# Reordered load/store schedule, split load of x group 6, and a re-cut final store shared between the SP and ACT queues

A Trainium2 kernel in Tile, reviewed for correctness before it was run.

## The reference

~~~python
import numpy as np
def setup_inputs():
    batch, m, k, n = 16, 512, 1024, 768
    return {
        "x": np.random.randn(batch, m, k).astype(np.float32),
        "weight": np.random.randn(k, n).astype(np.float32),
        "bias": np.random.randn(n).astype(np.float32),
        "residual": np.random.randn(batch, m, n).astype(np.float32),
    }
def reference(x: np.ndarray, weight: np.ndarray, bias: np.ndarray,
              residual: np.ndarray) -> np.ndarray:
    return (np.matmul(x, weight) + bias + residual).astype(np.float32)
import numpy as _np_drawn
_drawn = setup_inputs
def setup_inputs():
    _np_drawn.random.seed(127224572)
    return _drawn()
~~~

## The kernel before

This version passed the check below.

~~~python
from contextlib import ExitStack
import concourse.bass as bass
import concourse.tile as tile
from concourse import mybir
from concourse._compat import with_exitstack
FP32 = mybir.dt.float32
BF16 = mybir.dt.bfloat16
U32 = mybir.dt.uint32
ALU = mybir.AluOpType
P = 128
Q = 32
G = 8
B = 4
ORDER = ("x0a bias w x0b r0 x1a x1b r1 x2 r2 x3 r3 x4 st0 "
         "st1 r4 x5 r5 x6 st2 x7 r6 st3 r7 st4+ st6 st7a st7b st7c").split()
PARTS = {"": (0, 8), "a": (0, 4), "b": (4, 8)}
LAST_PARTS = {"a": (0, 3), "b": (3, 6), "c": (6, 8)}
SPLIT = "st7a"
APART, STEP = 16, 4
def shares(name):
    if name != SPLIT:
        return [slice(0, P)]
    return [slice(APART, P)] + [slice(m, APART, STEP) for m in range(STEP)]
@with_exitstack
def kernel_body(
    ctx: ExitStack,
    tc: tile.TileContext,
    x: bass.AP,
    weight: bass.AP,
    bias: bass.AP,
    residual: bass.AP,
    out: bass.AP,
):
    nc = tc.nc
    stored = ctx.enter_context(nc.semaphore("st"))
    late = 16 * sum(len(shares(name)) for name in ORDER if name[:2] == "st" and int(name[2]) > 2)
    nc.scalar.sem_inc(stored, late)
    with tc.tile_critical(name="all", no_gpsimd_drain=True):
        emit(nc, ctx, x, weight, bias, residual, out, stored, late)
    nc.sync.wait_ge(stored, late)
def emit(nc, es, x, weight, bias, residual, out, stored, late):
    x2d = x.flatten_outer_dims()
    res2d = residual.flatten_outer_dims()
    out2d = out.flatten_outer_dims()
    M, K = x2d.shape
    N = weight.shape[1]
    R = K // P
    KH = K // 2
    n_sub = M // P
    n_grp = n_sub // G
    n_bat = n_sub // B
    chunks = [(0, 512), (512, N - 512)]
    sp, act, dve, pool, pe = nc.sync, nc.scalar, nc.vector, nc.gpsimd, nc.tensor
    def sbuf(name, shape, dtype):
        return es.enter_context(nc.sbuf_tensor(name, shape, dtype))
    R_SLOT, X_SLOT = G * N, G * K
    X1, X0 = 4 * R_SLOT, 4 * R_SLOT + X_SLOT
    data = sbuf("data", [P, X0 + X_SLOT], FP32)
    w_sb = sbuf("w_sb", [P, R, N], BF16)
    bias_rows = sbuf("bias_rows", [P, N], FP32)
    bias_bc = sbuf("bias_bc", [P, N], FP32)
    xb = sbuf("xb", [P, 2, B, R // 2, 2 * Q, 2], BF16)
    warm = sbuf("warm", [P, 1], FP32)
    tq = sbuf("tq", [P, B, R // 2, 2, Q], U32)
    xt = sbuf("xt", [P, 2, B, R // 2, P], U32)
    po = es.enter_context(nc.psum_tensor("po", [P, 4, 1024], FP32))
    sems = {"st": stored}
    def sem(name):
        if name not in sems:
            sems[name] = es.enter_context(nc.semaphore(name))
        return sems[name]
    def wait(eng, name, value):
        eng.wait_ge(sem(name), value)
    class Rising:
        def __init__(self, eng, name, first, step):
            self.eng, self.name, self.step = eng, name, step
            self.reg = eng.alloc_register(f"r_{name}")
            eng.reg_mov(self.reg, first)
        def wait(self):
            self.eng.wait_ge(sem(self.name), self.reg)
            self.eng.reg_add(self.reg, self.reg, self.step)
    EV0, TM0 = 2, 1
    def group(ap, g):
        return ap[g * G * P:(g + 1) * G * P, :].rearrange("(p j) k -> p j k", p=P)
    def span(start, size):
        return data[:, start:start + size] if isinstance(start, int) else data[:, bass.ds(start, size)]
    def x_home(g):
        return X0 - (g % 2) * X_SLOT
    def x_rows(start, j, n):
        return span(start + j * K, n * K).rearrange("p (t k) -> p t k", k=K)
    def r_home(g):
        return (g % 4) * R_SLOT + ((g + 1) // n_grp) * (X0 - 3 * R_SLOT)
    def r_rows(start, j, n):
        return span(start + j * N, n * N).rearrange("p (j n) -> p j n", n=N)
    w_stage = span(3 * R_SLOT, R * N).rearrange("p (r n) -> p r n", n=N)
    w_rows = weight.rearrange("(p r) n -> p r n", p=P)
    def xb_words(c):
        return xb[:, c].rearrange("p t j a r -> p (t j a r)").bitcast(U32).rearrange(
            "p (t j q a) -> p t j q a", t=B, j=R // 2, q=2)
    def cast_x(start, half, c):
        part = x_rows(start, half * B, B)[:, :, c * KH:(c + 1) * KH]
        act.copy(out=xb[:, c],
                 in_=part.rearrange("p t (a j r) -> p t j a r", j=R // 2, r=2)).then_inc(sem("cast"), 1)
    def move_blocks(half, q):
        for m in range(P // Q):
            act.copy(out=xt[q * Q:(q + 1) * Q, half, :, :, m * Q:(m + 1) * Q],
                     in_=tq[m * Q:(m + 1) * Q, :, :, q]).then_inc(sem("mv"), 1)
    act.sem_inc(stored, -late)
    act.copy(out=warm[:], in_=nc.const_aps.tensor(0.0, [P, 1], FP32))
    xa, xo = Rising(act, "xa", 16, 16), Rising(act, "xb", 16, 16)
    tm, tqs = Rising(act, "tm", 1, 1), Rising(act, "tq", 1, 1)
    x_start, x_step = act.alloc_register("x_start"), act.alloc_register("x_step")
    act.reg_mov(x_start, X0)
    act.reg_mov(x_step, -X_SLOT)
    start = bass.RuntimeValue.of_register_unchecked(x_start, min_val=X1, max_val=X0)
    with act.Fori(0, n_grp):
        for half, loaded in ((0, xa), (1, xo)):
            loaded.wait()
            cast_x(start, half, 0)
            tm.wait()
            cast_x(start, half, 1)
            tqs.wait()
            for q in (0, 1):
                move_blocks(half, q)
        act.reg_add(x_start, x_start, x_step)
        act.reg_mul(x_step, x_step, -1)
    def transpose_blocks():
        dve.transpose(out=tq[:], in_=xb_words(0)).then_inc(sem("tq"), 1)
    def transpose_and_move(half):
        for q in (2, 3):
            words = xb_words(1)[:, :, :, q % 2]
            for m in range(P // Q):
                ins = dve.transpose(out=xt[q * Q:(q + 1) * Q, half, :, :, m * Q:(m + 1) * Q],
                                    in_=words[m * Q:(m + 1) * Q])
        ins.then_inc(sem("tm"), 1)
    def evacuate(home, j, n):
        rt = r_rows(home, j, n)
        dve.tensor_add(out=rt, in0=po[:, j % 4:j % 4 + n, :N], in1=rt).then_inc(sem("ev"), 1)
    dve.memset(bias_rows[:], 0.0).then_inc(sem("ev"), EV0)
    dve.sem_inc(sem("tm"), TM0)
    wait(dve, "bias", 16)
    dve.stream_shuffle(out=bias_bc[:], in_=bias_rows[:], mask=[0] * 32).then_inc(sem("bb"), 1)
    cast, pt, res = Rising(dve, "cast", 1, 1), Rising(dve, "pt", 2, 2), Rising(dve, "r", 16, 16)
    h_reg, h_tmp = dve.alloc_register("home"), dve.alloc_register("home_tmp")
    home = bass.RuntimeValue.of_register_unchecked(h_reg, min_val=0, max_val=X0)
    dve.reg_mov(h_reg, 0)
    with dve.Fori(0, n_grp) as g:
        for half in (0, 1):
            cast.wait()
            transpose_blocks()
            cast.wait()
            transpose_and_move(half)
            if half == 0:
                with dve.If(g > 0):
                    for j in (4, 6):
                        pt.wait()
                        evacuate(home, j, 2)
            else:
                res.wait()
                dve.reg_alu(h_reg, g, 4, ALU.python_mod)
                dve.reg_mul(h_reg, h_reg, R_SLOT)
                dve.reg_add(h_tmp, g, 1)
                dve.reg_alu(h_tmp, h_tmp, n_grp, ALU.python_divide)
                dve.reg_mul(h_tmp, h_tmp, X0 - 3 * R_SLOT)
                dve.reg_add(h_reg, h_reg, h_tmp)
                for j in (0, 2):
                    pt.wait()
                    evacuate(home, j, 2)
    last = r_home(n_grp - 1)
    wait(dve, "pt", n_sub - 2)
    evacuate(last, 4, 2)
    wait(dve, "add", 29)
    for j in (6, 7):
        wait(dve, "pt", n_sub - G + 1 + j)
        evacuate(last, j, 1)
    ev_end = EV0 + n_sub // 2 + 1
    for h in (0, 1):
        part = slice(h * (R // 2), (h + 1) * (R // 2))
        wait(pool, "w", 16)
        pool.tensor_copy(out=w_sb[:, part, :], in_=w_stage[:, part, :]).then_inc(sem("wc"), 1)
    wait(pool, "bb", 1)
    def add_bias(t):
        rt = r_rows(r_home(t // G), t % G, 2)
        pool.tensor_add(out=rt, in0=rt,
                        in1=bias_bc[:, None, :].to_broadcast((P, 2, N))).then_inc(sem("add"), 1)
    adds = 0
    added = {}
    for t in range(0, n_sub - 2, 2):
        wait(pool, "ev", EV0 + t // 2 + 1)
        add_bias(t)
        adds += 1
        added[t + 1] = adds
        if t == n_sub - G - 2:
            wait(pool, "r", 16 * n_grp)
            add_bias(n_sub - 2)
            adds += 1
            assert adds == 29
    landed = {}
    def load_into(name):
        before = landed.get(name, 0)
        landed[name] = before + 16
        if before:
            wait(sp, name, before)
        return name
    for name in ORDER:
        into = name
        if name == "bias":
            wait(sp, "ev", EV0)
            src, dst = bias[None, :].to_broadcast((P // Q, N)), bias_rows[0:P:Q, :]
        elif name[0] == "w":
            src, dst = w_rows, w_stage
        elif name[0] == "x":
            g, part = int(name[1]), name[2:]
            j0, j1 = PARTS[part]
            if g > 1 and part != "b":
                wait(sp, "cast", 2 * (2 * g - 2))
            if g == 3:
                wait(sp, "wc", 2)
                whole = 16 * sum(n[0] == "x" and len(n) == 2 and int(n[1]) < n_grp - 1 for n in ORDER)
                sp.sem_inc(sem("xb"), whole)
                landed["xb"] += whole
            into = load_into("xb" if part == "b" else "xa")
            src, dst = group(x2d, g)[:, j0:j1, :], x_rows(x_home(g), j0, j1 - j0)
        elif name[0] == "r":
            g = int(name[1])
            if g == n_grp - 1:
                wait(sp, "cast", 2 * (2 * g))
                if f"x{g}" in ORDER:
                    sp.sem_inc(sem("xb"), 16)
            elif g > 3:
                wait(sp, f"st{g - 4}", 16)
            into = load_into("r")
            src, dst = group(res2d, g), r_rows(r_home(g), 0, G)
        else:
            g, part = int(name[2]), name[3:]
            n = 2 if part == "+" else 1
            j0, j1 = (LAST_PARTS if g == n_grp - 1 else PARTS)[part.strip("+")]
            end = (g + n - 1) * G + j1
            if end == n_sub:
                wait(sp, "ev", ev_end)
            else:
                wait(sp, "add", added[(end - 1) | 1])
            src, dst = r_rows(r_home(g), j0, j1 - j0), group(out2d, g)[:, j0:j1, :]
            if n > 1:
                src = span(r_home(g), n * R_SLOT).rearrange("p (g k) -> p g k", g=n)
                dst = out2d[g * G * P:(g + n) * G * P, :].rearrange(
                    "(g p j) n -> p g (j n)", g=n, p=P)
            if g > 2:
                into = "st"
        for rows in shares(name):
            sp.dma_start(out=dst[rows] if name == SPLIT else dst,
                         in_=src[rows] if name == SPLIT else src).then_inc(sem(into), 16)
    half_bytes = B * (R // 2) * P * 4
    xt_end = nc.lookup_mloc(xt).addr + (P - 1) * 4
    step = pe.alloc_register("step")
    pe.reg_mov(step, -half_bytes)
    at = {}
    for i in range(B):
        for k in range(R):
            at[i, k] = pe.alloc_register(f"at_{i}_{k}")
            pe.reg_add(at[i, k], pe.zero_reg, xt_end + ((B + i) * (R // 2) + k // 2) * P * 4 + k % 2 * 2)
    def stationary(i, k):
        name = at[i, k].name
        return mybir.RegisterAccessPattern(
            ap=[[half_bytes, P], [2, P]], dtype=BF16, memsetref="xt_set", regref=name,
            is_regloc_offset=False, reg_ap_offset=name, const_ap_offset=0, const_sub_tensor_id=0)
    wait(pe, "wc", 2)
    mv, tm, ev = Rising(pe, "mv", 8, 8), Rising(pe, "tm", TM0 + 1, 1), Rising(pe, "ev", 1, 1)
    waits = {0: (mv, tm, ev), 2: (ev,)}
    with pe.Fori(0, n_bat):
        tiles = iter(range(B))
        for i in range(B):
            for rising in waits.get(i, ()):
                rising.wait()
                stepped = next(tiles)
                for k in range(R):
                    pe.reg_add(at[stepped, k], at[stepped, k], step)
            for k in range(R):
                for c, (n0, nl) in enumerate(chunks):
                    ins = pe.add_instruction(mybir.InstMatmult(
                        name=nc.get_next_instruction_name(),
                        ins=[pe.lower_ap(w_sb[:, k, n0:n0 + nl]), stationary(i, k)],
                        outs=[pe.lower_ap(po[:, i, n0:n0 + nl])],
                        start_tensor_calc=(k == 0),
                        stop_tensor_calc=(k == R - 1),
                        tile_size=(P, P), tile_position=(0, 0),
                        ldweights=None if c == 0 else False))
            ins.then_inc(sem("pt"), 1)
        pe.reg_sub(step, pe.zero_reg, step)
_INS = ['x', 'weight', 'bias', 'residual']
_OUTS = [((16, 512, 768), 'float32')]
def kernel(**inputs):
    import numpy as _np
    import concourse.bacc as _bacc
    import concourse.tile as _tile
    from concourse import mybir as _mybir
    from concourse.bass_utils import run_bass_kernel_spmd as _run
    nc = _bacc.Bacc("TRN2", target_bir_lowering=False, num_devices=1)
    arrays, args = {}, []
    for name in _INS:
        a = _np.ascontiguousarray(inputs[name])
        if a.dtype.kind in "iu":
            a = a.astype(_np.int64)
        arrays[f"in_{name}_dram"] = a
        args.append(nc.dram_tensor(f"in_{name}_dram", a.shape, _mybir.dt.from_np(a.dtype), kind="ExternalInput").ap())
    for i, (shape, dtype) in enumerate(_OUTS):
        dt = _mybir.dt.from_np(_np.dtype(dtype))
        args.append(nc.dram_tensor(f"out_{i}_dram", shape, dt, kind="ExternalOutput").ap())
    with _tile.TileContext(nc) as tc:
        kernel_body(tc, *args)
    r = _run(nc, [arrays], core_ids=[0])
    got = tuple(r.results[0][f"out_{i}_dram"] for i in range(len(_OUTS)))
    return got[0]
~~~

## The change

The change shortens the tail of the kernel. Group 6 of `x` is loaded in two halves so that casting can start earlier, and `st2` and `st3` move to other places in the SP queue. The four small strided pieces of the first final store are issued from the idle ACT queue once Pool's add count reaches `ADDS_A`. The rest of the last group then leaves in a single store, `st7b`, instead of two.

~~~diff
--- before.py
+++ after.py
@@ -11,11 +11,11 @@
 Q = 32
 G = 8
 B = 4
 ORDER = ("x0a bias w x0b r0 x1a x1b r1 x2 r2 x3 r3 x4 st0 "
-         "st1 r4 x5 r5 x6 st2 x7 r6 st3 r7 st4+ st6 st7a st7b st7c").split()
+         "st1 r4 x5 r5 st2 x6a x6b r6 x7 r7 st3 st4+ st6 st7a st7b").split()
 PARTS = {"": (0, 8), "a": (0, 4), "b": (4, 8)}
-LAST_PARTS = {"a": (0, 3), "b": (3, 6), "c": (6, 8)}
+LAST_PARTS = {"a": (0, 3), "b": (3, 8)}
 SPLIT = "st7a"
 APART, STEP = 16, 4
 def shares(name):
     if name != SPLIT:
@@ -79,8 +79,9 @@
         def wait(self):
             self.eng.wait_ge(sem(self.name), self.reg)
             self.eng.reg_add(self.reg, self.reg, self.step)
     EV0, TM0 = 2, 1
+    ADDS_A = n_sub // 2 - G // 2 + 3
     def group(ap, g):
         return ap[g * G * P:(g + 1) * G * P, :].rearrange("(p j) k -> p j k", p=P)
     def span(start, size):
         return data[:, start:start + size] if isinstance(start, int) else data[:, bass.ds(start, size)]
@@ -123,8 +124,13 @@
             for q in (0, 1):
                 move_blocks(half, q)
         act.reg_add(x_start, x_start, x_step)
         act.reg_mul(x_step, x_step, -1)
+    j0, j1 = LAST_PARTS["a"]
+    wait(act, "add", ADDS_A)
+    for rows in shares(SPLIT)[1:]:
+        act.dma_start(out=group(out2d, n_grp - 1)[rows, j0:j1, :],
+                      in_=r_rows(r_home(n_grp - 1), j0, j1 - j0)[rows]).then_inc(stored, 16)
     def transpose_blocks():
         dve.transpose(out=tq[:], in_=xb_words(0)).then_inc(sem("tq"), 1)
     def transpose_and_move(half):
         for q in (2, 3):
@@ -194,8 +200,9 @@
             wait(pool, "r", 16 * n_grp)
             add_bias(n_sub - 2)
             adds += 1
             assert adds == 29
+    assert added[n_sub - G + LAST_PARTS["a"][1]] == ADDS_A
     landed = {}
     def load_into(name):
         before = landed.get(name, 0)
         landed[name] = before + 16
@@ -246,11 +253,11 @@
                 dst = out2d[g * G * P:(g + n) * G * P, :].rearrange(
                     "(g p j) n -> p g (j n)", g=n, p=P)
             if g > 2:
                 into = "st"
-        for rows in shares(name):
-            sp.dma_start(out=dst[rows] if name == SPLIT else dst,
-                         in_=src[rows] if name == SPLIT else src).then_inc(sem(into), 16)
+        if name == SPLIT:
+            src, dst = src[shares(name)[0]], dst[shares(name)[0]]
+        sp.dma_start(out=dst, in_=src).then_inc(sem(into), 16)
     half_bytes = B * (R // 2) * P * 4
     xt_end = nc.lookup_mloc(xt).addr + (P - 1) * 4
     step = pe.alloc_register("step")
     pe.reg_mov(step, -half_bytes)
~~~

## The check

The check is the build for the chip, then a run in the instruction-level simulator with its race detector on. The run must end, and the outputs must be finite and agree with the reference within bounds. The ways it can end:

A. it passes
B. a data race: two accesses to the same memory (SBUF, PSUM or DRAM) that nothing orders, a PSUM bank conflict among them
C. a semaphore race: a wait that different increments can meet, or an increment or clear that is not ordered with a wait and can change what the wait sees
D. deadlock or hang: instructions wait on each other for ever, whether the build finds the cycle, the simulator stops, or the run times out
E. NaN or inf turns up in an output or on the way
F. wrong values: finite, but they differ from the reference by more than the check allows
G. a read of memory that was never written or still holds another tile's data, or an access out of bounds
H. the build refuses the kernel: no space, an operand or instruction that the hardware rules do not allow, or a check of the builder such as low-precision accumulation
I. the chip stops the program with an error

## The review, before the run

Sizes: n_sub = 64, n_grp = 8, R_SLOT = 6144, X_SLOT = 8192.

**x semaphores.** `xa` receives x0a, x1a, x2, x3, x4, x5, x6a and x7, which makes 128. ACT waits for 16 to 128, so this matches.

For `xb`, x0b and x1b give 32. `whole` now counts x2 to x5, which adds 64 and reaches 96. x6b makes 112, and the increment at r7 makes 128. That last increment follows `wait(sp, "cast", 2 * (2 * g))` = 28, so ACT has already passed its wait for 112. It cannot stand in for x6b. Safe.

**x6 slot.** x6a waits for cast 20, which means group 4, the previous owner of X0, is fully cast. x6b follows in SP program order. r7 overwrites X0 after cast 28, when x6 is fully cast. Safe.

**Moved stores.** st2 waits for add 12, which needs only x and r loads already issued. r6 still waits for st2. r7 lives in X0 and does not need st3. No cycle found.

**Store count.** `late` = 16 × (1 + 1 + 1 + 5 + 1) = 144. SP issues five late stores (80) and ACT four (64). The closing wait asks for the full total, so the mix of queues does no harm.

**ACT's share of st7a.** `ADDS_A` = 32 − 4 + 3 = 31. Pool's count is 28 at t=54, 29 after the early `add_bias(n_sub - 2)`, 30 at t=56, 31 at t=58 and 32 at t=60. So `added[59]` = 31, and the new assert holds. Rows j=0..2 are final at 31. The strided row slices were already accepted on SP, and both HWDGE queues can issue plain copies.

**st7b.** This is the place that deserves the least trust. `LAST_PARTS["b"]` is now (3, 8), so `end` = 56 + 8 = 64 = n_sub. The code takes the branch `if end == n_sub: wait(sp, "ev", ev_end)` with ev_end = 2 + 32 + 1 = 35, and never asks for an add count.

That branch was right for the old st7c, which held only j=6,7. Their bias goes in before evacuation, and DVE checks this with `wait(dve, "add", 29)`. It does not cover j=4,5.

Those rows are evacuated as ev 33. Pool then rewrites them in place at t=60, after `wait(pool, "ev", EV0 + t // 2 + 1)` = 33, as add 32. The old st7b, (3, 6), waited for `added[61]` = 32. No wait for 32 remains anywhere.

Other paths that might order the two:
- SP's largest add wait is 31, for st7a.
- DVE waits only for add 29 before its evacuations to ev 34 and 35.
- PE waits on wc, mv, tm and ev, never on add.
- ACT stops at add 31.

So ev 35 does not imply add 32. Pool's in-place write of j=4,5 of group 7 and the read by the st7b DMA are unordered.

**Timing.** PE needs about 2.6 µs per tile (8 × 768 columns at 2.4 GHz). ev 35 therefore comes roughly 4 µs after ev 33. By the Trainium skill's GPSIMD page, a two-input fp32 add costs about 2.2 ns per element, so 1536 elements take about 3.4 µs. Pool may well finish just in time, with correct values. That is luck rather than ordering, and a race detector that follows semaphores should report it. If Pool runs late, j=4,5 leave without bias.

**Numerics, shapes, initialisation.** bf16 casts, PSUM use and matmul flags are unchanged. Output rows 0..2 and 3..7 of group 7 are each stored once.

Chances: A 8%, B 84%, C 2%, D 1%, E 0.5%, F 2.5%, G 0.5%, H 1%, I 0.5%.

Forecast: B.

## The result

The version failed with a data race.

~~~text
RaceCondition: Single-core race (core 0)
READ(data) without proper synchronization with prior op WRITE(data) which is Pool instruction #39, but this READ is only synchronized with Pool instructions through #38. The current op is SDMA packets on HWDGE queue of SP (qSPDynamicHW) engines 0,1,2,3,4,5,6,7,8,9,10,11,12,13,14,15 (#28 on engine 0).
Prior Instruction I-252 :  PL TensorTensor wait:S[ev]>=33 out=[dt.float32@data_set+35840:[[40960, 128], [1, 1536]]] in=[dt.float32@data_set+35840:[[40960, 128], [1, 1536]], dt.float32@bias_bc_set:[[768, 128], [0, 2], [1, 768]]] op=AluOpType.add  update:S[add]++1
Current Instruction I-319 :  SP DMACopy wait:S[ev]>=35 out=[dt.float32@out_0_dram_set+5507328:[[6144, 128], [1, 3840]]] in=[dt.float32@data_set+35072:[[40960, 128], [1, 3840]]] queue=qSPDynamicHW mode=Copy oob_is_err=True cce_op=AluOpType.bypass single_packet=False ant_dge_precooked=True  update:S[st]+=16
~~~

## The repair

A later version passed the same check. Against the failing version:

~~~diff
--- before.py
+++ after.py
@@ -244,6 +244,7 @@
             j0, j1 = (LAST_PARTS if g == n_grp - 1 else PARTS)[part.strip("+")]
             end = (g + n - 1) * G + j1
             if end == n_sub:
+                wait(sp, "add", adds)
                 wait(sp, "ev", ev_end)
             else:
                 wait(sp, "add", added[(end - 1) | 1])
~~~

## Why

The fault comes from two lines taken together. The change widens the last store, `LAST_PARTS = {"a": (0, 3), "b": (3, 8)}`. It leaves the emitter's rule for the store that ends at the last row as it was: `if end == n_sub: wait(sp, "ev", ev_end)`.

For `st7b`, g = 7 and j1 = 8, so `end` = 56 + 8 = 64 = `n_sub`. SP therefore waits only for `ev_end` = 2 + 32 + 1 = 35. That is the right condition for j = 6 and 7. Their bias is put into the residual early by `add_bias(n_sub - 2)`, DVE requires that with `wait(dve, "add", 29)`, and the evacuation is their last write.

Rows j = 4 and 5 take the other order: DVE evacuates them first, then Pool adds the bias in place. Their evacuation raises `ev` to 33. In Pool's loop, t = 54 is add 28 and the early add is 29. After that t = 56, 58 and 60 are adds 30, 31 and 32. The t = 60 add waits for `EV0 + t // 2 + 1` = 33, which is the `wait:S[ev]>=33` of the prior instruction in the message.

The addresses agree. `r_home(7)` = 18432 + X0 − 18432 = X0 = 32768. Pool writes from 32768 + 4 × 768 = 35840 for 1536 elements. `st7b` reads from 32768 + 3 × 768 = 35072 for 3840 elements, which contains that range.

"Only synchronized with Pool instructions through #38" also follows. SP's largest add count is the one for `st7a`: `end` = 59, `added[59]` = 31. That covers the t = 58 add, and with it row j = 3. The next and last Pool add, #39, is number 32. Reaching `ev` 35 needs no Pool instruction after add 29, so it says nothing about add 32.

Before the change, `st7b` was (3, 6). Its `end` of 62 led to `added[61]` = 32, and `st7c` followed it on SP. Merging the two stores kept the wait of `st7c` and dropped that of `st7b`.

The repair adds `wait(sp, "add", adds)` in the same branch. At that point in the build `adds` holds its final value, 32, so `st7b` now follows Pool's last write. The old `ev` wait must stay, because add 32 implies only `ev` 33 and j = 6 and 7 land at 34 and 35. The new wait can close no cycle: add 32 needs `ev` 33 and Pool's earlier adds, and nothing that SP issues after this point.

Only `st7b` reaches the branch, since `st4+` ends at 48 and `st6` at 56. This is a cure: it supplies the missing order and hides nothing from the checker.

The repair is one line, and the repaired version passed. The split load of `x6`, the moved `st2` and `st3`, the four stores on ACT and `ADDS_A` are all unchanged in it, so they have nothing to do with this failure.

The evidence does not settle whether the failing version would have produced wrong values, since the check stopped at the race. Nor does it show what the extra wait costs in time.

## On a chip

Yes, it could do harm: nothing orders the DMA's read of j = 4 and 5 against Pool's in-place write, so a slow Pool add would let those rows of group 7 leave without bias, in part or whole. This rests on the code and on the Trainium skill's architecture overview, which says that engines run independently and that unsynchronised access to the same memory is a real hazard. How often it would happen on a chip was not run; the review's estimate leaves a margin below a microsecond.

## The review in hindsight

The review was right, and named the line, the rows and the missing count. The deciding step was to ask what the `end == n_sub` branch had been valid for: "That branch was right for the old st7c, which held only j=6,7." From there it set j = 4 and 5 of the enlarged store apart from j = 6 and 7, found Pool as the last writer of j = 4 and 5, and numbered that write as add 32.

It then closed the indirect paths by listing the largest add count that SP, DVE, PE and ACT each wait for. SP's 31 against Pool's 32 is what the message reports as #38 against #39. It also kept the timing estimate apart from the question of order, and so did not take probable correct values for a pass. The areas it marked safe were left untouched by the repair, and the repaired version passed.

## What to carry to other kernels

When two transfers are merged into one, the merged one needs the waits of both; check that a condition picked by its end point also covers its earlier rows. For each row in the new range, find the last writer and the semaphore count that proves that write done. Where rows of one buffer are finished by different engines in different orders, a single counter may not cover them all. A count that another engine is expected to reach later in time is not by itself an order.
